# Two-layer transformer trunk with four attention mixers and gated FFN

A Trainium2 kernel in raw Bass, and a series of changes to it. Each change is traced through the code, then its result is given.

The kernel runs two layers of a 256-token trunk as one stream of weight chunks, with small attention steps hung on each chunk index `u` by `steps()`. SP loads each chunk into one of four `w_raw` slots, ScalarE and VectorE split it into `w_hi` and `w_lo`, and TensorE multiplies it into the `acc` banks. Attention products go through the four banks of `att`, where `causal` first writes a bf16 mask through an identity product and adds the scores; their exponentials and probabilities live in the four slots of `eb`. Every compute engine walks the same `STEPS`, SP walks the chunks, and explicit semaphores order them: `Events` turns a step into a count, while `s_raw`, `s_hi`, `s_lo` and `s_ch` hand chunks along. Constants, masks and layer parameters arrive by DMAs with semaphores of their own.

## The inputs

The reference program's inputs, by name, type and shape:

~~~text
x: float32 [1, 256, 1024]
attn_norm_g: float32 [2, 1024]
w_in: float32 [2, 1024, 2956]
diff_qn_g: float32 [2, 32]
diff_kn_g: float32 [2, 32]
diff_lam: float32 [2, 4, 32]
diff_subln_g: float32 [2, 64]
moba_qn_g: float32 [2, 64]
moba_kn_g: float32 [2, 64]
nsa_qn_g: float32 [2, 64]
nsa_kn_g: float32 [2, 3, 64]
nsa_cmp_pe: float32 [2, 2, 32, 64]
nsa_cmp_w: float32 [2, 2, 2048, 64]
w_gate: float32 [2, 4, 1024, 1024]
b_gate: float32 [2, 4, 1024]
w_branch: float32 [2, 4, 256, 1024]
w_out: float32 [2, 1024, 1024]
ffn_norm_g: float32 [2, 1024]
w_ffn_gate: float32 [2, 1024, 2816]
w_ffn_up: float32 [2, 1024, 2816]
w_ffn_down: float32 [2, 2816, 1024]
~~~

## The kernel

This version passes the check below. Parts that the changes do not touch are left out, as marked.

~~~python
import math
from contextlib import ExitStack
import numpy as np
import concourse.bass as bass
from concourse import mybir
ALU = mybir.AluOpType
ACT = mybir.ActivationFunctionType
AX = mybir.AxisListType
F32 = mybir.dt.float32
F32R = mybir.dt.float32r
BF16 = mybir.dt.bfloat16
P = 128
SEQ, D_MODEL, DEPTH = 256, 1024, 2
NT = SEQ // P
KT = D_MODEL // P
H, HD = 4, 64
MIX = H * HD
DD = HD // 2
IN_COLS = 10 * MIX + 6 * HD + 3 * H
FFN = 2816
FC = 256
NC = 512
CMP_LEN, CMP_STRIDE, NCMP = 32, 16, 15
EPS = 1e-6
NEG = -1e30
SBQ, SBV, DFQ, DFK, DFV, MBQ, MBK, MBV, NSQ = (MIX * i for i in (0, 2, 3, 4, 5, 6, 7, 8, 9))
NKC = 10 * MIX
NKS, NVS, NKW, NVW, NGT = (NKC + HD * i for i in (2, 3, 4, 5, 6))
G_DQ, G_DK, G_MQ, G_MK, G_NQ, G_KC, G_KS, G_KW, G_SUB = 0, 32, 64, 128, 192, 256, 320, 384, 448
C_ID, C_TRI, C_ONE, C_R32, C_R64, C_CM, C_CZ, C_RC, C_REP, C_END = 0, 128, 256, 384, 416, 480, 512, 544, 576, 704
N_IN, N_GATE, N_FFN, N_DOWN = -(-IN_COLS // NC), 8, FFN // FC, FFN // P // 2
CHUNKS = ([("in", g, q) for g in range(N_IN) for q in range(4)]
# ... lines 33 to 37 left out
NCH = len(CHUNKS)
U_GATE, U_BR, U_OUT, U_FFN, U_DOWN = (next(n for n, c in enumerate(CHUNKS) if c[0] == k)
                                      for k in ("gate", "branch", "out", "ffn", "down"))
RAW, WR, LEAD = 4, 4, 2
def in_cols(g):
    return min(NC, IN_COLS - g * NC)
def steps():
    at = {u: [] for u in range(NCH + 2)}
    def put(u, *step):
        at[u].append(step)
# ... lines 48 to 124 left out
STEPS = steps()
ORDER = [s for u in range(NCH + 1) for s in STEPS[u]]
def keys(*kinds):
    return [s for s in ORDER if s[0] in kinds]
class Events:
    def __init__(self, sem, order):
        self.sem, self.order, self.count = sem, order, 0
        self.place = {k: n for n, k in enumerate(order)}
    def at(self, layer, key):
        return layer * len(self.order) + self.place[key] + 1
    def now(self, key):
        assert self.order[self.count % len(self.order)] == key, (key, self.order[self.count % len(self.order)])
        self.count += 1
        return self.sem
# ... lines 139 to 160 left out
def reader_of(step):
    return "dve" if step[0] in ("pair", "cs", "cv", "cr") else "act"
BANK_STEPS = [s for s in ORDER if banks_of(s)]
BANK_USES = {b: [s for s in BANK_STEPS if b in banks_of(s) and s[0] != "cum"] for b in range(4)}
def e_of(step):
    kind, a = step
    if kind == "z":
        return (2 * (a % 2), 2 * (a % 2) + 1), ("cum", a)
    if kind == "sm" and a[0] == "B":
        return (2 * (a[1] % 2), 2 * (a[1] % 2) + 1), ("pt", a)
    return (a[1] % 4,), ("pt", a)
E_STEPS = [s for s in ORDER if s[0] in ("z", "sm")]
PT_STEPS = [s for s in ORDER if s[0] in ("cum", "pt")]
def pv_step(s):
    return ("pv", ("A", s[1])) if s[0] == "cum" else ("pv", s[1])
def trunk_kernel(nc, x, w_in, w_gate, w_branch, w_out, w_ffn_gate, w_ffn_up, w_ffn_down,
                 norm_g, gains, lam, cmp_pe, cmp_w, b_gate, const, const16, out):
    with ExitStack() as ctx:
        def sem(name):
            return ctx.enter_context(nc.semaphore(name))
        base = nc.sbuf_base + (-nc.sbuf_base) % 64
        top = [base]
        def place(name, shape, dt, at=None):
            size = int(np.prod(shape[1:])) * (2 if dt == BF16 else 4)
            offset = top[0] if at is None else at
            if at is None:
                top[0] += size + (-size) % 32
            return nc.alloc_sbuf_tensor_at(name, shape, dt, offset=offset)
        w_raw = place("w_raw", [P, RAW, 2, NC], F32)
# ... lines 190 to 216 left out
        kcvt = place("kcvt", [P, SEQ], F32)
        eb = place("eb", [P, 4, 384], F32)
        ptb = place("ptb", [P, 2, 384], F32)
        ptc = place("ptc", [P, NT, P], F32)
        cblk = place("cblk", [P, CMP_LEN, 32], F32)
        vblk = place("vblk", [P, H, HD], F32)
        cst = place("cst", [P, C_END], F32)
        cst16 = place("cst16", [P, P + 2 * 384], BF16)
        gn = place("gn", [P, 512], F32)
        gt = place("gt", [P, 2 * KT], F32)
        pet = place("pet", [P, CMP_LEN], F32)
        lamb = place("lamb", [P, 4, DD], F32)
# ... lines 229 to 246 left out
        nbias = [sm(112 + 4 * i, 4) for i in range(2)]
        sums = [sm(120 + 4 * i, 4) for i in range(2)]
        coef = [sm(128 + 4 * i, 4) for i in range(2)]
        ng = sm(136, 24)
        cmx, csum = sm(160, 8), sm(168, 8)
        nlam, lsum, lexp = sm(176, 1), sm(178, 2), sm(180, 2)
        kcss, kcr = small[0:16, 184:186], small[0:16, 186:188]
        obss = sm(190, 8)
        obr = sm(200, 8)
        xms = sm(210, 2)
        acc = [ctx.enter_context(nc.psum_tensor(f"acc{i}", [P, NC], F32)) for i in range(4)]
        att = ctx.enter_context(nc.psum_tensor("att", [P, 4, NC], F32))
        ident, negtri, negone = cst[:, C_ID:C_ID + P], cst[:, C_TRI:C_TRI + P], cst[:, C_ONE:C_ONE + P]
        ident16, mask_a, mask_s = cst16[:, 0:P], cst16[:, P:P + 384], cst16[:, P + 384:P + 768]
        rope32 = cst[:, C_R32:C_R32 + 32].rearrange("p (t a r) -> p t a r", t=NT, a=2)
        rope64 = cst[:, C_R64:C_R64 + 64].rearrange("p (t a r) -> p t a r", t=NT, a=2)
        cmask = cst[:, C_CM:C_CM + 32].rearrange("p (t n) -> p t n", t=NT)
        czero = cst[:, C_CZ:C_CZ + 32].rearrange("p (t n) -> p t n", t=NT)
        ropec = cst[0:16, C_RC:C_RC + 32].rearrange("p (a r) -> p a r", a=2)
        s_const = sem("const_landed")
        s_mask = sem("masks_landed")
        s_gt = sem("norm_gains_landed")
        s_x = sem("x_landed")
        s_raw = [sem(f"raw_landed{i}") for i in range(RAW)]
        s_small = sem("layer_params_landed")
        s_cw = sem("cmp_w_landed")
        s_bg = [sem(f"bias_landed{i}") for i in range(2)]
        s_out = sem("out_written")
        s_hi = sem("w_hi_ready")
        s_lo = sem("w_lo_ready")
        s_ch = sem("chunk_done")
        s_init = sem("buffers_cleared")
        att_keys = [s for s in ORDER if (banks_of(s) and s[0] != "o") or s[0] in ("pv", "cpv")]
        att_done = Events(sem("att_done"), att_keys)
        read_act = Events(sem("att_read_act"), [s for s in BANK_STEPS if reader_of(s) == "act" and s[0] != "z"])
        read_dve = Events(sem("att_read_dve"), [s for s in BANK_STEPS if reader_of(s) == "dve"])
        hi_done = Events(sem("pair_hi_done"), keys("pair"))
# ... lines 284 to 287 left out
        dve_misc = Events(sem("vector_small"), [s for s in ORDER if s[0] in (
            "lambda", "prep", "ngate", "kcprep", "subln", "cbuild", "sm", "p", "sp", "cp")])
        cs_exp = Events(sem("cs_max_done"), keys("cs"))
        cs_exp0 = Events(sem("lambda_sums"), keys("lambda"))
# ... lines 292 to 297 left out
        pool_done = Events(sem("gpsimd_done"), [s for s in ORDER if s[0] in (
            "stats", "prep", "kcprep", "subln") or (s[0] == "merge" and s[1][0] in (1, 2))])
        def chunk(l, u):
            return l * NCH + u
# ... lines 302 to 317 left out
        def raw_value(n):
            return 16 * sum(2 if CHUNKS[m % NCH][0] == "ffn" else 1 for m in range(n % RAW, n + 1, RAW))
        def width(u):
            return in_cols(CHUNKS[u][1]) if CHUNKS[u][0] == "in" else NC
        def previous(l, uses, step):
            n = uses.index(step)
            return (l, uses[n - 1]) if n else ((l - 1, uses[-1]) if l else None)
        block = ctx.enter_context(nc.Block())
        @block.sync
        def _(sp):
            def load_chunk(n):
                l, u = divmod(n, NCH)
                if n >= RAW:
                    sp.wait_ge(s_lo, n - RAW + 1)
                for src, cols in weight(l, u):
                    sp.dma_start(w_raw[:, n % RAW, :, cols], src.rearrange("(k p) n -> p k n", p=P)
                                 ).then_inc(s_raw[n % RAW], 16)
            sp.dma_start(xs[:, :, :], x[0].rearrange("(t p) d -> p t d", p=P)).then_inc(s_x, 16)
            sp.dma_start(cst[:, :], const).then_inc(s_const, 16)
            sp.dma_start(gt[:, :], norm_g[0]).then_inc(s_gt, 16)
            for l in range(DEPTH):
                for u in range(NCH):
                    load_chunk(chunk(l, u))
                    if u == 1:
                        if l == 0:
                            sp.dma_start(cst16[:, :], const16).then_inc(s_mask, 16)
                        else:
                            sp.wait_ge(pool_done.sem, pool_done.at(l - 1, ("stats", "f")))
                        sp.dma_start(gn[:, :], gains[l].partition_broadcast(P)).then_inc(s_small, 16)
                        sp.dma_start(lamb[:, :, :], lam[l].partition_broadcast(P)).then_inc(s_small, 16)
                        sp.dma_start(pet[:, :], cmp_pe[l]).then_inc(s_small, 16)
                    if u == 3:
                        if l:
                            sp.wait_ge(att_done.sem, att_done.at(l - 1, ("pair", ("h", N_FFN - 1))))
                        sp.dma_start(cw[:, :, :], cmp_w[l]).then_inc(s_cw, 16)
                    if CHUNKS[u][0] == "gate" and CHUNKS[u][1] % 2 == 0 and CHUNKS[u][2] == 0:
                        i = CHUNKS[u][1] // 2
                        if i >= 2:
                            sp.wait_ge(dve_acc.sem, dve_acc.at(l, ("zg", 2 * i - 3)))
                        elif l:
                            sp.wait_ge(dve_acc.sem, dve_acc.at(l - 1, ("zg", 2 * i + 5)))
                        sp.dma_start(bg[:, i % 2, :], b_gate[l, i].partition_broadcast(P)
                                     ).then_inc(s_bg[i % 2], 16)
                    if u == U_FFN + 6 and l + 1 < DEPTH:
                        sp.wait_ge(read_dve.sem, read_dve.at(l, ("pair", ("f", KT // 2 - 1))))
                        sp.dma_start(gt[:, :], norm_g[l + 1]).then_inc(s_gt, 16)
            for c in range(2):
                sp.wait_ge(dve_acc.sem, dve_acc.at(DEPTH - 1, ("xadd", ("down", c))))
                sp.dma_start(out[0, :, c * NC:(c + 1) * NC].rearrange("(t p) d -> p t d", p=P),
                             xs[:, :, c * NC:(c + 1) * NC]).then_inc(s_out, 16)
            sp.wait_ge(s_out, 32)
        @block.tensor
        def _(pe):
            def bank_free(l, step):
                for b in banks_of(step):
                    prev = previous(l, BANK_USES[b], step)
                    if prev:
                        before = ("cum", prev[1][1]) if prev[1][0] == "z" else prev[1]
                        ev = read_dve if reader_of(before) == "dve" else read_act
                        pe.wait_ge(ev.sem, ev.at(prev[0], before))
            def products(l, u):
# ... lines 379 to 381 left out
                N = width(u)
# ... lines 383 to 385 left out
                hi, lo, k0 = {"branch": (ot_hi, ot_lo, 2 * a), "out": (xt_hi, xt_lo, 2 * a),
                              "down": (ht_hi, ht_lo, 2 * a)}.get(kind, (xt_hi, xt_lo, 2 * b))
                if kind in ("in", "ffn") and a == 0:
                    pe.wait_ge(read_dve.sem, read_dve.at(l, ("pair", ("xf"[kind == "ffn"], b))))
                if kind == "branch" and b == 0:
                    pe.wait_ge(read_dve.sem, read_dve.at(l, ("pair", ("o", a))))
                if kind == "out" and b == 0:
                    pe.wait_ge(read_dve.sem, read_dve.at(l, ("pair", ("m", a))))
                if kind == "down" and b == 0:
                    pe.wait_ge(read_dve.sem, read_dve.at(l, ("pair", ("h", a))))
                if first:
                    if kind == "in" and a >= 2:
                        pe.wait_ge(proj_out.sem, proj_out.at(l, ("proj", a - 2)))
                    elif kind == "in" and l:
                        pe.wait_ge(dve_acc.sem, dve_acc.at(l - 1, ("xadd", ("down", a))))
                    elif kind == "gate" and a < 2:
                        pe.wait_ge(proj_out.sem, proj_out.at(l, ("proj", N_IN - 2 + a)))
                    elif kind == "gate":
# ... lines 404 to 415 left out
                for t in range(NT):
                    dst = acc[pair + t][:, 0:N]
                    tok = slice(t * P, (t + 1) * P)
                    for k in range(2):
                        pe.matmul(dst, hi[:, k0 + k, tok], wh[:, k, 0:N], start=first and k == 0, stop=False)
                        pe.matmul(dst, hi[:, k0 + k, tok], wl[:, k, 0:N], start=False, stop=False)
                        last_mm = pe.matmul(dst, lo[:, k0 + k, tok], wh[:, k, 0:N], start=False,
                                            stop=last and k == 1)
                last_mm.then_inc(s_ch, 1)
            def pair(l, step):
                (what, kp), b = step[1], banks_of(step)[0]
                bank_free(l, step)
                if what == "x":
                    if l:
                        pe.wait_ge(dve_acc.sem, dve_acc.at(l - 1, ("xadd", ("down", kp // 2))))
                    elif kp == 0:
                        pe.wait_ge(s_x, 16)
                        pe.wait_ge(s_const, 16)
                if what == "f":
                    pe.wait_ge(dve_acc.sem, dve_acc.at(l, ("xadd", ("out", kp // 2))))
# ... lines 436 to 467 left out
            def causal(b, mask, q, k, swap=False):
                pe.matmul(att[:, b, 0:384], ident16, mask, start=True, stop=False, skip_group_check=True)
                if swap:
                    pe.matmul(att[:, b, 0:256], k[:, 0:P], q[:, 0:256], start=False, stop=False,
                              skip_group_check=True)
                    return pe.matmul(att[:, b, 256:384], k[:, P:2 * P], q[:, P:2 * P], start=False,
                                     stop=True, skip_group_check=True)
                pe.matmul(att[:, b, 0:P], q[:, 0:P], k[:, 0:P], start=False, stop=False,
                          skip_group_check=True)
                return pe.matmul(att[:, b, P:384], q[:, P:2 * P], k[:, 0:256], start=False, stop=True,
                                 skip_group_check=True)
            def scores(l, step):
                kind, a = step
                bank_free(l, step)
                if kind == "z":
                    r = slice(64 * (a % 2), 64 * (a % 2) + 64)
                    if a == 0:
                        pe.wait_ge(read_act.sem, read_act.at(l, ("qk", "Ak")))
                        if l == 0:
                            pe.wait_ge(s_mask, 16)
                    mm = causal(S0 + a % 2, mask_a, qk1[r, a // 2, :], qk1[r, 2 + a // 2, :], swap=True)
                    mm.then_inc(att_done.now(step), 1)
                    return
                mixer, h = a
                if h == 0:
                    pe.wait_ge(read_act.sem, read_act.at(l, ("qk", mixer + "k")))
                if mixer == "B":
                    for m in range(2):
                        r = slice(64 * (h % 2) + 32 * m, 64 * (h % 2) + 32 * m + 32)
                        mm = causal(S0 + m, mask_s, qk2[r, h // 2, :], qk2[r, 2 + h // 2, :])
                elif mixer == "C":
                    r = slice(64 * (h % 2), 64 * (h % 2) + 64)
# ... lines 500 to 505 left out
            def cumulate(l, step):
                h = step[1]
                b = S0 + h % 2
                sp_t = eb[:, 2 * (h % 2) + 1, :]
                pe.wait_ge(dve_misc.sem, dve_misc.at(l, ("sp", h)))
                pe.matmul(att[:, b, 0:384], negtri, sp_t, start=False, stop=False, skip_group_check=True)
                pe.matmul(att[:, b, P:2 * P], negone, sp_t[:, 256:384], start=False, stop=True,
                          skip_group_check=True).then_inc(att_done.now(step), 1)
            def transpose_p(l, step):
# ... lines 515 to 519 left out
                else:
# ... lines 521 to 523 left out
                    for s in range(3):
                        mm = pe.transpose(att[:, TP, s * P:(s + 1) * P], eb[:, e, s * P:(s + 1) * P], ident)
                mm.then_inc(att_done.now(step), 1)
            def times_v(l, step):
# ... lines 528 to 533 left out
                if mixer == "A":
                    pe.wait_ge(proj_out.sem, proj_out.at(l, ("proj", 1)))
                if m == 0 and mixer != "D":
                    bank_free(l, ("o", mixer))
                own = mixer != "D"
                for t in range(NT):
                    dst = att[:, OB, t * MIX + h * HD:t * MIX + (h + 1) * HD]
                    for s in range(t + 1):
                        mm = pe.matmul(dst, ptb[:, pb, (t + s) * P:(t + s + 1) * P], proj[:, s, v0:v0 + HD],
                                       start=own and s == 0, stop=s == t, skip_group_check=True)
                mm.then_inc(att_done.now(step), 1)
            def compress(l, step):
                bank_free(l, step)
                pe.wait_ge(dve_misc.sem, dve_misc.at(l, ("cbuild", None)))
                pe.wait_ge(s_cw, 16 * (l + 1))
                for j in range(CMP_LEN):
                    b, r = (S0, slice(0, 64)) if step[0] == "ck" else (S1, slice(64, 128))
                    mm = pe.matmul(att[0:16, b, 0:HD], cblk[r, j, 0:16], cw[r, j, :],
                                   start=j == 0, stop=j == CMP_LEN - 1)
                mm.then_inc(att_done.now(step), 1)
# ... lines 554 to 601 left out
        def _(act):
            copy = ACT.Copy
            def split(n):
                if n >= DEPTH * NCH:
                    return
                if n >= WR:
                    act.wait_ge(s_ch, n - WR + 1)
                act.wait_ge(s_raw[n % RAW], raw_value(n))
                N = width(n % NCH)
                act.activation(w_hi[:, n % WR, :, 0:N], w_raw[:, n % RAW, :, 0:N], copy).then_inc(s_hi, 1)
            def pair_hi(l, step):
                (what, kp), b = step[1], banks_of(step)[0]
# ... lines 614 to 619 left out
                if what in "xf":
                    if l == 0 or what == "x":
                        act.wait_ge(s_gt, 16 * (l + 1))
                    for k in range(2):
                        g = gt[:, 2 * kp + k + (KT if what == "f" else 0):][:, 0:1]
# ... lines 625 to 628 left out
            def qk_copy(l, step):
                name = step[1]
                act.wait_ge(att_done.sem, att_done.at(l, step))
                if name == "Dc":
                    if l:
                        act.wait_ge(att_done.sem, att_done.at(l - 1, ("cs", None)))
                    act.activation(kcvt[:, :], att[:, TP, 0:SEQ], copy).then_inc(read_act.now(step), 1)
                    return
                dst = (qk1 if name[0] in "AC" else qk2)[:, 0 if name[1] == "q" else 2:][:, 0:2, :]
                act.activation(dst.rearrange("p m t -> p (m t)"), att[:, TP, :], copy,
                               scale=HD ** -0.5 if name == "Aq" else 1.0).then_inc(read_act.now(step), 1)
            def e_free(l, step):
                mine = e_of(step)[0]
                uses = [s for s in E_STEPS if set(e_of(s)[0]) & set(mine)]
                for e in mine:
                    prev = previous(l, [s for s in uses if e in e_of(s)[0]], step)
                    if prev:
                        act.wait_ge(att_done.sem, att_done.at(prev[0], e_of(prev[1])[1]))
            def pt_free(l, step):
                n = l * len(PT_STEPS) + PT_STEPS.index(step) - 2
                if n >= 0:
                    act.wait_ge(att_done.sem, att_done.at(n // len(PT_STEPS), pv_step(PT_STEPS[n % len(PT_STEPS)])))
                return PT_STEPS.index(step) % 2
            def exps(l, step):
# ... lines 653 to 659 left out
                for i in range(maps):
                    b = banks_of(step)[i]
                    e = e_of(step)[0][i]
                    for t, cols in enumerate((slice(0, P), slice(P, 384))):
                        j = maps * t + i
                        ins = act.activation(eb[:, e, cols], att[:, b, cols], ACT.Exp, scale=scale,
                                             bias=nbias[r][:, j:j + 1], accum_out=sums[r][:, j:j + 1])
                ins.then_inc(read_act.now(step), 1)
# ... lines 668 to 670 left out
            for l in range(DEPTH):
                for u in range(NCH):
                    for step in STEPS[u]:
                        kind, a = step
                        if kind == "proj":
# ... lines 676 to 678 left out
                            N = in_cols(a)
                            for t in range(NT):
                                ins = act.activation(proj[:, t, a * NC:a * NC + N], acc[2 * (a % 2) + t][:, 0:N],
                                                     copy, scale=xr["x"][:, t:t + 1])
                            ins.then_inc(proj_out.now(step), 1)
                        elif kind == "act":
                            act.wait_ge(s_ch, chunk(l, U_FFN + 4 * a + 4))
                            if a == 0:
                                act.wait_ge(pool_done.sem, pool_done.at(l, ("stats", "f")))
                            else:
                                act.wait_ge(dve_acc.sem, dve_acc.at(l, ("act", a - 1)))
                            for t in range(NT):
                                ins = act.activation(silu[:, t, :], acc[2 * (a % 2) + t][:, 0:FC], ACT.Silu,
                                                     scale=xr["f"][:, t:t + 1])
                            ins.then_inc(act_misc.now(step), 1)
                    split(chunk(l, u) + LEAD)
                    for step in STEPS[u]:
                        kind, a = step
                        if kind == "pair":
                            pair_hi(l, step)
                        elif kind == "stats":
                            if a == "x" and l == 0:
                                act.wait_ge(s_x, 16)
                            else:
                                prev = (l - 1, ("xadd", ("down", 1))) if a == "x" else (l, ("xadd", ("out", 1)))
                                act.wait_ge(dve_acc.sem, dve_acc.at(*prev))
                            for t in range(NT):
                                ins = act.activation(osb[:, t, :], xs[:, t, :], ACT.Square, accum_out=xss[:, t:t + 1])
                            ins.then_inc(act_misc.now(step), 1)
# ... lines 708 to 712 left out
                        elif kind == "z":
                            act.wait_ge(att_done.sem, att_done.at(l, step))
                            e_free(l, step)
                            t1 = eb[:, 2 * (a % 2), :]
                            for f, kw in ((ACT.Abs, {}), (ACT.Exp, {"scale": -1.0}), (ACT.Ln, {"bias": 1.0})):
                                ins = act.activation(t1, att[:, S0 + a % 2, 0:384] if f == ACT.Abs else t1, f, **kw)
# ... lines 719 to 729 left out
                        elif kind == "pt":
                            act.wait_ge(att_done.sem, att_done.at(l, step))
                            pb = pt_free(l, step)
                            act.activation(ptb[:, pb, :], att[:, TP, 0:384], copy).then_inc(read_act.now(step), 1)
                        elif kind == "cpt":
                            act.wait_ge(att_done.sem, att_done.at(l, step))
                            if l:
                                act.wait_ge(att_done.sem, att_done.at(l - 1, ("cpv", None)))
                            act.activation(ptc[:, :, :].rearrange("p t q -> p (t q)"), att[:, TP, 0:SEQ], copy
                                           ).then_inc(read_act.now(step), 1)
                        elif kind == "o":
# ... lines 741 to 743 left out
                            act.activation(osb[:, :, i * MIX:(i + 1) * MIX],
                                           att[:, OB, :].rearrange("p (t d) -> p t d", t=NT), copy
                                           ).then_inc(read_act.now(step), 1)
                        elif kind == "prep":
# ... lines 748 to 773 left out
                        elif kind == "kct":
                            act.wait_ge(att_done.sem, att_done.at(l, step))
                            act.activation(kcvt[:, 0:16], att[:, TP, 0:16], copy).then_inc(read_act.now(step), 1)
                        elif kind == "cs":
                            act.wait_ge(cs_exp.sem, cs_exp.at(l, step))
# ... lines 779 to 785 left out
        def _(dve):
            chain = [0]
            def settled(ins):
                ins.then_inc(s_dve, 1)
                chain[0] += 1
                dve.wait_ge(s_dve, chain[0])
            def split(n):
                if n >= DEPTH * NCH:
                    return
                dve.wait_ge(s_hi, n + 1)
                N = width(n % NCH)
                dve.tensor_tensor(w_lo[:, n % WR, :, 0:N], w_raw[:, n % RAW, :, 0:N],
                                  w_hi[:, n % WR, :, 0:N].bitcast(F32), ALU.subtract).then_inc(s_lo, 1)
            def pair_lo(l, step):
                (what, kp), b = step[1], banks_of(step)[0]
                dve.wait_ge(hi_done.sem, hi_done.at(l, step))
                hi, lo = {"o": (ot_hi, ot_lo), "h": (ht_hi, ht_lo)}.get(what, (xt_hi, xt_lo))
                if what in "xf":
                    for k in range(2):
                        g = gt[:, 2 * kp + k + (KT if what == "f" else 0):][:, 0:1]
                        ins = dve.scalar_tensor_tensor(out=lo[:, 2 * kp + k, :], in0=att[:, b, k * SEQ:(k + 1) * SEQ],
                                                       scalar=g, in1=hi[:, 2 * kp + k, :].bitcast(F32),
                                                       op0=ALU.mult, op1=ALU.subtract)
                else:
                    ins = dve.tensor_tensor(lo[:, 2 * kp:2 * kp + 2, :].rearrange("p k t -> p (k t)"), att[:, b, :],
                                            hi[:, 2 * kp:2 * kp + 2, :].rearrange("p k t -> p (k t)").bitcast(F32),
                                            ALU.subtract)
                ins.then_inc(read_dve.now(step), 1)
# ... lines 814 to 819 left out
            for l in range(DEPTH):
                for u in range(NCH + (l == DEPTH - 1)):
                    late = ([s for s in STEPS[NCH]] if u == 0 and l else [])
                    for ll, step in [(l - 1, s) for s in late] + [(l, s) for s in STEPS[u]]:
                        kind, a = step
# ... lines 825 to 861 left out
                                ins = dve.scalar_tensor_tensor(
                                    out=hid[:, a % 2, t, :], in0=acc[2 * (a % 2) + t][:, FC:2 * FC],
                                    scalar=xr["f"][:, t:t + 1], in1=silu[:, t, :], op0=ALU.mult, op1=ALU.mult)
                            ins.then_inc(dve_acc.now(step), 1)
                    if u == NCH:
                        continue
                    split(chunk(l, u) + LEAD)
                    for step in STEPS[u]:
                        kind, a = step
                        if kind == "pair":
                            pair_lo(l, step)
                        elif kind == "lambda":
                            dve.wait_ge(s_small, 48 * (l + 1))
                            lv = lamb[:, :, :].rearrange("p (a b) d -> p a b d", b=2)
                            lp = rot_l[:, :].rearrange("p (a d) -> p a d", a=2)
                            settled(dve.tensor_tensor(lp, lv[:, :, 0, :], lv[:, :, 1, :], ALU.mult))
                            dve.tensor_reduce(lsum, lp, AX.X, ALU.add).then_inc(cs_exp0.now(step), 1)
                            dve.wait_ge(act_misc.sem, act_misc.at(l, step))
                            settled(dve.tensor_tensor(nlam, lexp[:, 1:2], lexp[:, 0:1], ALU.subtract))
                            dve.tensor_scalar(nlam, nlam, -lam_init(l), None, ALU.add).then_inc(dve_misc.now(step), 1)
                        elif kind == "prep":
                            dve.wait_ge(act_misc.sem, act_misc.at(l, step))
                            d = DD if a == "B" else HD
                            n = NT * 2 * MIX // d
                            prev = {"B": ("prep", "D"), "C": ("prep", "B"), "D": ("prep", "C")}[a]
# ... lines 887 to 893 left out
                        elif kind == "subln":
                            dve.wait_ge(sub_sq.sem, sub_sq.at(l, step))
                            dve.tensor_reduce(obss, osq[:, :, :].rearrange("p t (h d) -> p (t h) d", d=HD),
                                              AX.X, ALU.add).then_inc(dve_misc.now(step), 1)
                        elif kind == "sp":
                            dve.wait_ge(s_zc, 3 * (l * H + a + 1))
                            dve.scalar_tensor_tensor(out=eb[:, 2 * (a % 2) + 1, :], in0=att[:, S0 + a % 2, 0:384], scalar=0.0,
                                                     in1=eb[:, 2 * (a % 2), :], op0=ALU.max, op1=ALU.add
                                                     ).then_inc(dve_misc.now(step), 1)
                        elif kind == "sm":
# ... lines 904 to 912 left out
                        elif kind == "p":
# ... lines 914 to 920 left out
                            if mixer == "B":
                                c2 = coef[r].rearrange("p (t m) -> p m t", m=2)[:, 1, :]
                                settled(dve.tensor_scalar(c2, c2, nlam, None, ALU.mult))
                                for t, cols in enumerate((slice(0, P), slice(P, 384))):
                                    ins = dve.tensor_scalar(eb[:, e + 1, cols], eb[:, e + 1, cols],
                                                            coef[r][:, 2 * t + 1:2 * t + 2], None, ALU.mult)
                                settled(ins)
                                for t, cols in enumerate((slice(0, P), slice(P, 384))):
                                    ins = dve.scalar_tensor_tensor(out=eb[:, e, cols], in0=eb[:, e, cols],
                                                                   scalar=coef[r][:, 2 * t:2 * t + 1], in1=eb[:, e + 1, cols],
                                                                   op0=ALU.mult, op1=ALU.add)
                            else:
# ... lines 933 to 988 left out
        def _(pool):
            chain = [0]
            def settled(ins):
                ins.then_inc(s_pool, 1)
                chain[0] += 1
                pool.wait_ge(s_pool, chain[0])
            def rsqrt(dst, sumsq, n, exps_):
                settled(pool.tensor_scalar(dst, sumsq, 1.0 / n, EPS, ALU.mult, ALU.add))
                return pool.tensor_tensor(dst, dst, exps_, ALU.pow)
            def rotate(v, table, r, shape, buf):
                h = r // 2
                a, b = buf
                cos, sin = table
                pool.tensor_tensor(a, v[..., 0:r], cos, ALU.mult)
                pool.tensor_tensor(b[..., 0:h], v[..., h:r], sin[..., 0:h], ALU.mult)
                settled(pool.tensor_tensor(b[..., h:r], v[..., 0:h], sin[..., h:r], ALU.mult))
                return pool.tensor_tensor(v[..., 0:r], a, b, ALU.add)
# ... lines 1006 to 1022 left out
            pool.memset(half, -0.5).then_inc(s_phalf, 1)
            pool.wait_ge(s_phalf, 1)
            pool.wait_ge(s_const, 16)
            for l in range(DEPTH):
                for u in range(NCH):
                    for step in STEPS[u]:
                        kind, a = step
                        if kind == "stats":
                            pool.wait_ge(act_misc.sem, act_misc.at(l, step))
                            rsqrt(xr[a], xss, D_MODEL, half[:, 0:NT]).then_inc(pool_done.now(step), 1)
                        elif kind == "prep":
                            pool.wait_ge(dve_misc.sem, dve_misc.at(l, step))
                            pool.wait_ge(s_small, 48 * (l + 1))
                            d = DD if a == "B" else HD
                            n = NT * 2 * MIX // d
                            settled(rsqrt(rs[:, 0:n], ss[:, 0:n], d, half[:, 0:n]))
                            rr = rs[:, 0:n].rearrange("p (t u) -> p t u", t=NT)
                            if a == "D":
                                v = proj[:, :, NSQ:NSQ + MIX].rearrange("p t (u d) -> p t u d", d=HD)
                                settled(prep(v, rr[:, :, 0:H], (G_NQ,), HD, rope64))
                                ins = prep(kdup[:, :, :, :], rr[:, :, H:2 * H], (G_KS, G_KW), HD, rope64)
                            else:
                                c0 = DFQ if a == "B" else MBQ
                                v = proj[:, :, c0:c0 + 2 * MIX].rearrange("p t (u d) -> p t u d", d=d)
                                ins = prep(v, rr, (G_DQ, G_DK) if a == "B" else (G_MQ, G_MK), d,
# ... lines 1048 to 1061 left out
                        elif kind == "subln":
# ... lines 1063 to 1077 left out
                            pool.wait_ge(pool_done.sem, pool_done.at(l, step))
                        elif kind == "merge" and a[0] in (1, 2):
                            pool.wait_ge(dve_acc.sem, dve_acc.at(l, step))
                            cols = slice(a[1] * NC, (a[1] + 1) * NC)
                            pool.tensor_tensor(merged[:, :, cols], merged[:, :, cols], prod[:, :, cols], ALU.add
                                               ).then_inc(pool_done.now(step), 1)
def lam_init(l):
    return 0.8 - 0.6 * math.exp(-0.3 * l)
def rope_table(positions, width):
    r = width // 4
    inv = np.float32(500000.0) ** (-np.arange(r // 2, dtype=np.float32) * np.float32(2.0) / np.float32(r))
    ang = positions.astype(np.float32)[:, None] * inv[None, :].astype(np.float32)
    c, s = np.cos(ang).astype(np.float32), np.sin(ang).astype(np.float32)
    return np.concatenate([c, c, -s, s], axis=1)
def constants():
    p = np.arange(P)
    c = np.zeros((P, C_END), np.float32)
    c[:, C_ID:C_ID + P] = np.eye(P)
    c[:, C_TRI:C_TRI + P] = -(p[:, None] >= p[None, :]).astype(np.float32)
    c[:, C_ONE:C_ONE + P] = -1.0
    pos = np.arange(SEQ)
    tile = lambda t: t.reshape(NT, P, -1).transpose(1, 0, 2).reshape(P, -1)
    c[:, C_R32:C_R32 + 32] = tile(rope_table(pos, DD))
    c[:, C_R64:C_R64 + 64] = tile(rope_table(pos, HD))
    ends = CMP_STRIDE * np.arange(16) + CMP_LEN - 1
    seen = (ends[None, :] <= pos[:, None]) & (np.arange(16)[None, :] < NCMP)
    c[:, C_CM:C_CM + 32] = tile(np.where(seen, 0.0, NEG).astype(np.float32))
    c[:, C_CZ:C_CZ + 32] = tile(seen.astype(np.float32))
    c[0:16, C_RC:C_RC + 32] = rope_table(ends, HD)
    for h in range(H):
        c[0:16, C_REP + 32 * h:C_REP + 32 * h + 16] = np.eye(16)
    m = np.zeros((P, P + 2 * 384), np.float32)
    m[:, 0:P] = np.eye(P)
    strict = np.where(p[:, None] < p[None, :], 0.0, NEG)
    causal = np.where(p[None, :] <= p[:, None], 0.0, NEG)
    for at, mask in ((P, strict), (P + 384, causal)):
        m[:, at:at + P] = mask
        m[:, at + 256:at + 384] = mask
    import ml_dtypes
    return c, m.astype(ml_dtypes.bfloat16)
def kernel(x, attn_norm_g, w_in, diff_qn_g, diff_kn_g, diff_lam, diff_subln_g, moba_qn_g, moba_kn_g,
           nsa_qn_g, nsa_kn_g, nsa_cmp_pe, nsa_cmp_w, w_gate, b_gate, w_branch, w_out, ffn_norm_g,
           w_ffn_gate, w_ffn_up, w_ffn_down):
    import concourse.bacc as bacc
    from concourse.bass_utils import run_bass_kernel_spmd as run
    L = DEPTH
    arr = lambda a: np.ascontiguousarray(a)
    columns = lambda g: np.asarray(g).reshape(L, KT, P).transpose(0, 2, 1)
    const, const16 = constants()
    arrays = {
        "x": x, "w_in": w_in, "w_gate": w_gate, "w_branch": w_branch, "w_out": w_out,
        "w_ffn_gate": w_ffn_gate, "w_ffn_up": w_ffn_up, "w_ffn_down": w_ffn_down,
        "norm_g": np.concatenate([columns(attn_norm_g), columns(ffn_norm_g)], axis=2),
        "gains": np.concatenate([np.asarray(a).reshape(L, -1) for a in (
            diff_qn_g, diff_kn_g, moba_qn_g, moba_kn_g, nsa_qn_g, nsa_kn_g, diff_subln_g)], axis=1),
        "lam": np.asarray(diff_lam),
        "cmp_pe": np.asarray(nsa_cmp_pe).transpose(0, 1, 3, 2).reshape(L, P, CMP_LEN),
        "cmp_w": np.asarray(nsa_cmp_w).reshape(L, 2, CMP_LEN, HD, HD).transpose(0, 1, 3, 2, 4)
                   .reshape(L, P, CMP_LEN, HD),
        "b_gate": b_gate, "const": const, "const16": const16,
    }
    nc = bacc.Bacc("TRN2", target_bir_lowering=False, num_devices=1)
    feeds, args = {}, {}
    for name, a in arrays.items():
        a = arr(a)
        feeds[f"in_{name}"] = a
        args[name] = nc.dram_tensor(f"in_{name}", a.shape, mybir.dt.from_np(a.dtype), kind="ExternalInput").ap()
    out = nc.dram_tensor("out_x", (1, SEQ, D_MODEL), F32, kind="ExternalOutput").ap()
    trunk_kernel(nc, **args, out=out)
    r = run(nc, [feeds], core_ids=[0])
    return r.results[0]["out_x"]
~~~

## The check

Each version is built for the chip and then run in the instruction-level simulator with its race detector on. The run must end, and the outputs must be finite and agree with the reference within bounds. A version can fail by a data race (a PSUM bank conflict among them), a semaphore race, a deadlock, NaN or inf, wrong values, a read of memory that it has not written, or a refusal by the build. The simulator fills memory that was never written with NaN and refuses most reads of bytes that still belong to an earlier tile.

## Change 1, to the kernel above

~~~diff
--- before.py
+++ after.py
@@ -174,7 +174,7 @@
 def pv_step(s):
     return ("pv", ("A", s[1])) if s[0] == "cum" else ("pv", s[1])
 def trunk_kernel(nc, x, w_in, w_gate, w_branch, w_out, w_ffn_gate, w_ffn_up, w_ffn_down,
-                 norm_g, gains, lam, cmp_pe, cmp_w, b_gate, const, const16, out):
+                 norm_g, gains, lam, cmp_pe, cmp_w, b_gate, const, masks, out):
     with ExitStack() as ctx:
         def sem(name):
             return ctx.enter_context(nc.semaphore(name))
@@ -256,6 +256,7 @@
         xms = sm(210, 2)
         acc = [ctx.enter_context(nc.psum_tensor(f"acc{i}", [P, NC], F32)) for i in range(4)]
         att = ctx.enter_context(nc.psum_tensor("att", [P, 4, NC], F32))
+        masks32 = eb[:, :, :].rearrange("p e n -> p (e n)")[:, 0:P + 2 * 384]
         ident, negtri, negone = cst[:, C_ID:C_ID + P], cst[:, C_TRI:C_TRI + P], cst[:, C_ONE:C_ONE + P]
         ident16, mask_a, mask_s = cst16[:, 0:P], cst16[:, P:P + 384], cst16[:, P + 384:P + 768]
         rope32 = cst[:, C_R32:C_R32 + 32].rearrange("p (t a r) -> p t a r", t=NT, a=2)
@@ -265,6 +266,7 @@
         ropec = cst[0:16, C_RC:C_RC + 32].rearrange("p (a r) -> p a r", a=2)
         s_const = sem("const_landed")
         s_mask = sem("masks_landed")
+        s_mask16 = sem("masks_in_bf16")
         s_gt = sem("norm_gains_landed")
         s_x = sem("x_landed")
         s_raw = [sem(f"raw_landed{i}") for i in range(RAW)]
@@ -340,7 +342,7 @@
                     load_chunk(chunk(l, u))
                     if u == 1:
                         if l == 0:
-                            sp.dma_start(cst16[:, :], const16).then_inc(s_mask, 16)
+                            sp.dma_start(masks32, masks).then_inc(s_mask, 16)
                         else:
                             sp.wait_ge(pool_done.sem, pool_done.at(l - 1, ("stats", "f")))
                         sp.dma_start(gn[:, :], gains[l].partition_broadcast(P)).then_inc(s_small, 16)
@@ -692,6 +694,9 @@
                                                      scale=xr["f"][:, t:t + 1])
                             ins.then_inc(act_misc.now(step), 1)
                     split(chunk(l, u) + LEAD)
+                    if l == 0 and u == 3:
+                        act.wait_ge(s_mask, 16)
+                        act.activation(cst16[:, :], masks32, copy).then_inc(s_mask16, 1)
                     for step in STEPS[u]:
                         kind, a = step
                         if kind == "pair":
@@ -1113,8 +1118,7 @@
     for at, mask in ((P, strict), (P + 384, causal)):
         m[:, at:at + P] = mask
         m[:, at + 256:at + 384] = mask
-    import ml_dtypes
-    return c, m.astype(ml_dtypes.bfloat16)
+    return c, m
 def kernel(x, attn_norm_g, w_in, diff_qn_g, diff_kn_g, diff_lam, diff_subln_g, moba_qn_g, moba_kn_g,
            nsa_qn_g, nsa_kn_g, nsa_cmp_pe, nsa_cmp_w, w_gate, b_gate, w_branch, w_out, ffn_norm_g,
            w_ffn_gate, w_ffn_up, w_ffn_down):
@@ -1123,7 +1127,7 @@
     L = DEPTH
     arr = lambda a: np.ascontiguousarray(a)
     columns = lambda g: np.asarray(g).reshape(L, KT, P).transpose(0, 2, 1)
-    const, const16 = constants()
+    const, masks = constants()
     arrays = {
         "x": x, "w_in": w_in, "w_gate": w_gate, "w_branch": w_branch, "w_out": w_out,
         "w_ffn_gate": w_ffn_gate, "w_ffn_up": w_ffn_up, "w_ffn_down": w_ffn_down,
@@ -1134,7 +1138,7 @@
         "cmp_pe": np.asarray(nsa_cmp_pe).transpose(0, 1, 3, 2).reshape(L, P, CMP_LEN),
         "cmp_w": np.asarray(nsa_cmp_w).reshape(L, 2, CMP_LEN, HD, HD).transpose(0, 1, 3, 2, 4)
                    .reshape(L, P, CMP_LEN, HD),
-        "b_gate": b_gate, "const": const, "const16": const16,
+        "b_gate": b_gate, "const": const, "masks": masks,
     }
     nc = bacc.Bacc("TRN2", target_bir_lowering=False, num_devices=1)
     feeds, args = {}, {}
~~~

The change loads the masks as fp32 into `eb` through `masks32`, has ScalarE copy them into `cst16` at `u == 3` of layer 0 with an increment of `s_mask16`, and leaves TensorE waiting on `s_mask`. Two things are to be checked: whether the copy into `cst16` is ordered before every read in `causal`, and whether no other use of `eb` overlaps the staged masks before ScalarE has read them.

`pe.wait_ge(s_mask, 16)` counts only the DMA into `masks32`. The wait above it is for `read_act` at `("qk", "Ak")`, which ScalarE increments in `qk_copy`. Mixer `A`'s queries and keys are columns 0 to 511, the whole of `in` group 0, whose chunks are `u` 0 to 3, so that step cannot stand before pass `u == 3`, where the copy into `cst16` precedes the steps. The Trainium skill's PSUM page states that ScalarE's queue is strict FIFO and that an engine's increment fires on completion, so the `Ak` count covers the copy. The other mixers wait at `h == 0` for their own, later `qk` copies.

`masks32` takes 896 of the 1536 columns of `eb`: slots 0 and 1 and 128 columns of slot 2. Its DMA is issued at `u == 1` of layer 0, ahead of any use of `eb`, and ScalarE waits for `s_mask` at 16 before reading. The `z` and `exps` writes follow the copy in ScalarE's own queue, and they wait for `att_done` of products that TensorE issues after its wait for `read_act` at `("qk", "Ak")`, whose count covers the copy. VectorE's `sp` waits on `s_zc` for what `z` wrote, and its `p` rescales what `exps` wrote, so both come later still.

Verdict: it passes the check.

Result: the version passed the check.

## Change 2, to the kernel above

~~~diff
--- before.py
+++ after.py
@@ -871,7 +871,7 @@
                         if kind == "pair":
                             pair_lo(l, step)
                         elif kind == "lambda":
-                            dve.wait_ge(s_small, 48 * (l + 1))
+                            dve.wait_ge(s_small, 16 * 4 * (l + 1))
                             lv = lamb[:, :, :].rearrange("p (a b) d -> p a b d", b=2)
                             lp = rot_l[:, :].rearrange("p (a d) -> p a d", a=2)
                             settled(dve.tensor_tensor(lp, lv[:, :, 0, :], lv[:, :, 1, :], ALU.mult))
@@ -1032,7 +1032,7 @@
                             rsqrt(xr[a], xss, D_MODEL, half[:, 0:NT]).then_inc(pool_done.now(step), 1)
                         elif kind == "prep":
                             pool.wait_ge(dve_misc.sem, dve_misc.at(l, step))
-                            pool.wait_ge(s_small, 48 * (l + 1))
+                            pool.wait_ge(s_small, 16 * 4 * (l + 1))
                             d = DD if a == "B" else HD
                             n = NT * 2 * MIX // d
                             settled(rsqrt(rs[:, 0:n], ss[:, 0:n], d, half[:, 0:n]))
~~~

The change raises the value that the `lambda` step on VectorE and the `prep` step on GpSimd wait for on `s_small` from `48 * (l + 1)` to `16 * 4 * (l + 1)`. Two things are to be checked: whether `s_small` can reach the new value at each layer without progress that depends on these waits, and whether that value implies that the layer's `gn` and `lamb` have landed.

SP issues three DMAs a layer that increment `s_small`, those of `gn`, `lamb` and `pet`, 16 each. In layer 0 the count stops at 48, while `lambda` waits for `16 * 4 * 1`, which is 64. The next increment belongs to layer 1's `gn` load, behind all of layer 0's chunk loads. VectorE, parked at `lambda` in pass `u`, has issued `split` through chunk `u + 2`, so `s_lo` ends at `u + 3`. SP's load of chunk `u + 7` waits for `u + 4`. `nlam` feeds mixer `B`'s `p` step, so `lambda` lies well before the end of layer 0 and SP cannot get past it. VectorE waits for SP and SP for VectorE. GpSimd's `prep` asks for the same 64, behind a `dve_misc` wait that VectorE has to meet.

The count 48 already holds all of layer 0's loads on `s_small`, `gn` and `lamb` among them. The value 64 adds nothing for layer 0 and is never reached; both layers together give 96 against layer 1's 128.

Verdict: it deadlocks.

Result: the version deadlocked.

~~~text
DeadlockException: Deadlock detected!
simulate(): machine quiescent with 42 timeline(s) still parked — deadlock:
  core 0 I-120: parked on SemWait { wait: SyncWait { sync_type: semaphore, id: 114, ant_name: Some("w_lo_ready"), wait_mode: sem_ge_imm, wait_value: Some(6), wait_reg: None }, receive_overhead_ns: 0 }
  core 0 I-5692: parked on SemWait { wait: SyncWait { sync_type: semaphore, id: 126, ant_name: Some("lambda_sums"), wait_mode: sem_ge_imm, wait_value: Some(1), wait_reg: None }, receive_overhead_ns: 8 }
  core 0 I-5694: parked on DeviceAcquire { device: Engine { engine: Activation, component: WAIT_STAGE }, role: OTHER, parts: DeviceParts { mask: 65535, mode: 0 } }
[cut]
~~~

## Change 3, on top of change 1

~~~diff
--- before.py
+++ after.py
@@ -486,7 +486,7 @@
                     if a == 0:
                         pe.wait_ge(read_act.sem, read_act.at(l, ("qk", "Ak")))
                         if l == 0:
-                            pe.wait_ge(s_mask, 16)
+                            pe.wait_ge(s_mask16, 1)
                     mm = causal(S0 + a % 2, mask_a, qk1[r, a // 2, :], qk1[r, 2 + a // 2, :], swap=True)
                     mm.then_inc(att_done.now(step), 1)
                     return
~~~

The change makes TensorE's wait before the first `z` product of layer 0 use `s_mask16` at 1 in place of `s_mask` at 16. Two things are to be checked: whether ScalarE reaches the increment of `s_mask16` without waiting on work that TensorE issues after this wait, and whether the wait orders the write of `cst16` before every read of `ident16`, `mask_a` and `mask_s`.

ScalarE's increment of `s_mask16` stands in pass `u == 3` of layer 0, behind `split(chunk(l, u) + LEAD)`, which is chunk 5 and needs `s_ch` at 2, and behind `s_mask`, whose DMA SP issues at `u == 1` with no wait ahead of it. The first `z` product needs mixer `A`'s keys, which lie in `in` group 0, chunks 0 to 3, so TensorE has issued the products of chunks 0 and 1 long before. Its preceding wait, `read_act` at `("qk", "Ak")`, is also met only by a ScalarE step after the copy. No circle forms, and the single increment meets the 1.

The copy writes all of `cst16[:, :]`, 896 columns, covering `ident16`, `mask_a` and `mask_s`. The increment rides on that activation, and the Trainium skill's PSUM page has engine-attached increments fire on completion. The wait stands directly before the first `causal`. The other mixers' scores wait at `h == 0` for `qk` copies whose columns start at 768 or beyond, later in ScalarE's FIFO queue. Nothing writes `cst16` again.

Verdict: it passes the check.

Result: the version passed the check.
